# A change to a kernel

A Trainium2 kernel in raw Bass. Each change is traced through the code before it is run; then its result is given, and at the end why.

## The inputs

From the reference program:

~~~python
D_MODEL = 1024
BATCH = 1
SEQ = 256
DEPTH = 2
CHUNK = 64
Q_BLOCK = 128
N_BRANCHES = 3
BRANCH_WIDTH = 512
SB_HEADS = 8
SB_HEAD_DIM = BRANCH_WIDTH // SB_HEADS
CONV_CHANNELS = BRANCH_WIDTH
CONV_WIDTH = 31
GLA_HEADS = 4
GLA_KEY_DIM = BRANCH_WIDTH // 2
GLA_VALUE_DIM = BRANCH_WIDTH
GLA_HEAD_K = GLA_KEY_DIM // GLA_HEADS
GLA_HEAD_V = GLA_VALUE_DIM // GLA_HEADS
GLA_GATE_RANK = 16
GLA_GATE_TAU = 16.0
D_FF = 2816
NORM_EPS = 1e-6
IN_WIDTHS = (
    BRANCH_WIDTH, BRANCH_WIDTH, BRANCH_WIDTH,
    2 * CONV_CHANNELS,
    GLA_KEY_DIM, GLA_KEY_DIM, GLA_VALUE_DIM,
    GLA_VALUE_DIM,
    GLA_GATE_RANK,
    N_BRANCHES * D_MODEL,
)
IN_WIDTH = sum(IN_WIDTHS)
MEM_LEN = 256
HEAD_DIM = 64
LRU_WIDTH = 256
LRU_BLOCKS = 4
LRU_BLOCK = LRU_WIDTH // LRU_BLOCKS
CONV_WIDTH_2 = 4
LRU_C = 8.0
FOX_HEADS = 8
FOX_WIDTH = FOX_HEADS * HEAD_DIM
RET_HEADS = 4
RET_WIDTH = RET_HEADS * HEAD_DIM
MIX_WIDTH = LRU_WIDTH + FOX_WIDTH + RET_WIDTH
IN_WIDTH_2 = sum(SPLIT_SIZES)
def setup_inputs(seed=0):
    out = dict(first_inputs(seed))
    for name, value in second_inputs(seed + 1).items():
        if name != "x":
            out[name + "_2"] = value
    return out
def setup_inputs(seed=0):
    import zlib
    import numpy as np
    out = dict(_drawn_inputs(seed))
    spreads = {}
    factors = {'conv_ln_b': 2.773,
     'gla_b_alpha': 7.75,
     'post_mix_g_2': 4.241,
     'conv_b_2': 3.51,
     'b_rg_2': 8.0,
     'b_ig_2': 8.0,
     'pre_cross_g_2': 4.788,
     'post_cross_g_2': 4.456,
     'mem_norm_g_2': 2.884,
     'pre_ffn_g_2': 3.739,
     'post_ffn_g_2': 5.347}
    for name, (base, spread) in spreads.items():
        noise = np.random.default_rng([zlib.crc32(name.encode()), seed]).standard_normal(out[name].shape)
        drawn = base * np.exp(spread * noise) if base else spread * noise
        out[name] = __import__('jax').numpy.asarray(drawn.astype(out[name].dtype))
    for name, factor in factors.items():
        out[name] = (out[name] * factor).astype(out[name].dtype)
    return out
~~~

## The kernel

This version passes the check below. Parts that the changes do not touch are left out, as marked.

~~~python
from contextlib import ExitStack
import numpy as np
import concourse.bass as bass
from concourse import mybir
F32 = mybir.dt.float32
F32R = mybir.dt.float32r
I32 = mybir.dt.int32
ALU = mybir.AluOpType
ACT = mybir.ActivationFunctionType
AX = mybir.AxisListType
P = 128
DEPTH = 2
T = 256
TT = T // P
D = 1024
KD = D // P
F = 2816
FC = 256
NCHUNK = F // FC
RAW_RING = 5
HIGH_RING = 4
AHEAD = HIGH_RING - 1
PAST = HIGH_RING
EPS = 1e-6
BW = 512
# ... lines 26 to 28 left out
TAU = 16.0
# ... lines 30 to 34 left out
U_FFN = 3 * NCHUNK
# ... lines 36 to 40 left out
NARROW = {l * U_LAYER_A + U_FFN + 1: KD * RANK for l in range(DEPTH)}
# ... lines 42 to 49 left out
CONST = {}
def _constants():
    i = np.arange(P)
    parts = {
        "ident": np.eye(P),
        "ones": np.ones((P, P)),
        "tri_ge": (i[:, None] >= i[None, :]) * 1.0,
        "tri_le": (i[:, None] <= i[None, :]) * 1.0,
        "sb_keep": (i[:, None] < i[None, :]) * 1.0,
# ... lines 59 to 70 left out
    at = 0
# ... lines 72 to 76 left out
PACK_A = {"conv_w": (0, 4 * CW), "conv_b": (124, 4), "ln_g": (128, 4), "ln_b": (132, 4), "gla_g": (136, 4),
          "w_alpha": (140, 256), "b_alpha": (396, 256)}
PACK_A_W = 652
PACK_B = {"conv_w": (0, 8), "conv_b": (8, 2), "b_r": (10, 2), "b_i": (12, 2), "lam": (14, 2), "fox_b": (16, 8),
          "w_r": (24, 256), "w_i": (280, 256)}
PACK_B_W = 536
class Signals:
# ... lines 84 to 87 left out
        if stage not in self.sems:
            self.sems[stage] = self.make(stage)
        return self.sems[stage]
    def done(self, stage, step):
        steps = self.seen.setdefault((stage, self.layer), [])
        assert step not in steps, (stage, step)
        steps.append(step)
        return self._sem(stage), 1
    def after(self, stage, step, layer):
        if not self.counted:
            return self._sem(stage), layer + 1
        steps = self.counted[stage, 0]
        assert self.counted.get((stage, layer)) == steps, stage
        return self._sem(stage), layer * len(steps) + steps.index(step) + 1
# ... lines 102 to 104 left out
def _program(ctx, nc, d, out, counted):
    def sb(name, shape, dt=F32):
        return ctx.enter_context(nc.sbuf_tensor(name, shape, dt))
    def sem(name):
        return ctx.enter_context(nc.semaphore(name))
    S = Signals(sem, counted)
    done, after = S.done, S.after
    ps = ctx.enter_context(nc.psum_tensor("ps", [P, 8, 512], F32))
# ... lines 113 to 115 left out
    w_lo = sb("w_lo", [P, RAW_RING, 2048], F32R)
    w_hi = sb("w_hi", [P, HIGH_RING, 2048], F32R)
    hT_hi = sb("hT_hi", [P, KD, T], F32R)
    hT_lo = sb("hT_lo", [P, KD, T], F32R)
# ... lines 120 to 126 stand in the diff
    pack = sb("pack", [P, max(PACK_A_W, PACK_B_W)])
    stat = sb("stat", [P, 128])
    SCRATCH = 17200
    scratch = sb("scratch", [P, SCRATCH])
    def konst(name):
        at, w = CONST[name]
        return const[:, at:at + w]
    ident = konst("ident")
    def packed(table, name):
        at, w = table[name]
# ... lines 137 to 142 left out
    ss_out, bias_out, std_out, rstd_out = column(2 * TT), column(TT), column(TT), column(TT)
# ... lines 144 to 153 left out
    wide = shared(2048)
    xn = wide.rearrange("p (t n) -> p t n", t=TT)
# ... lines 156 to 159 left out
    gqk_f, gv_f, gr_f, gqT_f = a_mem(1024), a_mem(1024), a_mem(1024), a_mem(512)
# ... lines 161 to 187 left out
    fqk_f = b_mem(2048)
# ... lines 189 to 204 left out
    fl_f = b_mem(1024)
# ... lines 206 to 221 left out
    lru = [wide[:, 512 * n:512 * n + 512] for n in range(4)]
    km = xn
    cq = xn
    cqT = fqk_f.rearrange("p (c t) -> p c t", c=KD)
# ... lines 226 to 245 stand in the diff
    stored, memory_loaded = sem("stored"), sem("memory_loaded")
    pe_free = sem("pe_free")
    class Layer:
        def __init__(self, block, l):
            self.l = l
            self.b = block == "B"
            self.unit0 = l * U_LAYER_B + DEPTH * U_LAYER_A if self.b else l * U_LAYER_A
            self.sub0 = l * 3 + 3 * DEPTH if self.b else l * 3
        def unit(self, k):
            return self.unit0 + k
        def ffn(self, n):
# ... lines 257 to 262 stand in the diff
    def cross_bank(g):
        return 2 * g if g < 2 else 2 + g
    block = ctx.enter_context(nc.Block())
    @block.sync
    def _(sp):
        def unit(L, k, halves):
            u = L.unit(k)
            if u >= RAW_RING:
                sp.wait_ge(unit_done, u - RAW_RING + 1)
            for dst, src in halves:
                sp.dma_start(dst, src).then_inc(raw_landed[u % RAW_RING], 16)
        def rows(w, l, k0, n, c0, width):
            return w[bass.ds(l, 1), k0:k0 + n * P, c0:c0 + width].rearrange("o (k p) n -> p (o k) n", p=P)
        def square(L, k, w, k0, c0):
            dst = raw[:, L.unit(k) % RAW_RING, :].rearrange("p (k n) -> p k n", k=4)
            unit(L, k, [(dst[:, 2 * i:2 * i + 2, :], rows(w, L.l, k0 + 2 * P * i, 2, c0, 512)) for i in range(2)])
# ... lines 279 to 281 left out
        def gate_up(L, k, kh, wg, wu, c):
            dst = raw[:, L.unit(k) % RAW_RING, :].rearrange("p (k g n) -> p k g n", k=4, g=2)
            halves = []
# ... lines 285 to 292 left out
        def ffn(L, k0, wg, wu, wd):
            for kh in range(2):
                gate_up(L, k0 + kh, kh, wg, wu, 0)
            def chunk(c, k):
                gate_up(L, k, 0, wg, wu, c)
                gate_up(L, k + 1, 1, wg, wu, c)
                down(L, k + 2, wd, c - 1)
            for c in range(1, NCHUNK):
                chunk(c, k0 + 3 * c - 1)
            down(L, k0 + U_FFN - 1, wd, NCHUNK - 1)
# ... lines 303 to 327 left out
        for l in range(DEPTH):
# ... lines 329 to 342 left out
            for name in ("w_out_2", "w_cq_2", "w_co_2"):
                for kh in range(2):
                    for half in range(2):
                        square(L, k, d[name], 512 * kh, 512 * half)
                        k += 1
# ... lines 348 to 376 stand in the diff
        def weights(L, k):
            pe.wait_ge(low_ready, L.unit(k) + 1)
        by4 = lambda w: w.rearrange("p (k n) -> p k n", k=4)
        by2 = lambda w: w.rearrange("p (k n) -> p k n", k=2)
        hT, bT = (hT_hi, hT_lo), (bT_hi, bT_lo)
        def first(wait):
# ... lines 383 to 414 stand in the diff
                    at = (c % 2) * T + t * P
                    mm = nc.tensor.transpose(ps[:, banks + c // 2, at:at + P], src[:, t, c * P:(c + 1) * P], ident)
            return mm
        def ffn(L, n, j, k0):
            f = L.ffn(n)
            early, mid = lambda t, half: ps[:, t, :], lambda t, half: ps[:, 6 + t, :]
            acc = lambda t, half: ps[:, 2 * t + half, :]
            def gate_up(M, k):
                for kh in range(2):
                    square(M, k + kh, hT, 4 * kh, mid, kh == 0, kh == 1)
            def hidden(c):
                pe.wait_ge(hid_ready, f * NCHUNK + (c + 1))
                for i in range(2):
                    for t in range(TT):
                        mm = nc.tensor.transpose(ps[:, 4, i * T + t * P:i * T + (t + 1) * P],
                                                 hid[:, t, i * P:(i + 1) * P], ident)
                mm.then_inc(hid_turned, 1)
            def down(M, k, c, start, before=None, left=bT, tiles=(KD, KD + 1), mark=None):
                weights(M, k)
# ... lines 434 to 440 stand in the diff
            banks_free(L, j, 1)
            if n:
                memory_turn(L.l)
            square(L, k0 + 3, hT, 4, mid, False, True)
            if n:
                pe.wait_ge(*after("memory_low", "t1k1", L.l))
            down(L, k0 + 4, 0, True)
            for c in range(2, NCHUNK - 1):
                hidden(c - 1)
                gate_up(L, k0 + 3 * c - 1)
                down(L, k0 + 3 * c + 1, c - 1, False)
            end, c = k0 + U_FFN - 1, NCHUNK - 1
            hidden(c - 1)
            gate_up(L, end - 3)
            down(L, end - 1, c - 1, False, first(lambda t: hidden(c) if t else None))
            down(L, end, c, False, rows_lead(L, j + 1), hT, (0, 1), lambda t: (ffn_out, 1))
            rows_led(L, j + 1)
        def pair(n):
            return lambda t, half: ps[:, 2 * (n % 2) + t, :]
        def narrow(L, k, width, j):
            weights(L, k)
            pe.wait_ge(hT_ready, L.sub(j, 4, 4))
            high, low = split(L, k, lambda w: w[:, 0:KD * width].rearrange("p (k n) -> p k n", k=KD))
            passes = ((hT_hi, high), (hT_hi, low), (hT_lo, high))
# ... lines 465 to 591 left out
        def mixer_a(L):
            l, k = L.l, U_FFN
            evicted = list(A_CHUNKS)
            steps = {("gla_v", 1): [gla_alpha], ("gla_r", 1): [gla_decays],
                     ("conv_a", 1): [gla_updates], ("conv_g", 1): [gla_reads], ("sb_q", 0): [conv_turn],
                     ("sb_k", 0): [sb_turn_q], ("sb_k", 1): [gla_turn], ("sb_v", 0): [sb_turn_k]}
            for n, name in enumerate(evicted):
                if n < 2:
                    banks_free(L, 1, n)
                else:
# ... lines 602 to 608 stand in the diff
                        k += 1
                    for step in steps.get((name, kh), ()):
# ... lines 611 to 782 left out
        def mixer_b(L):
# ... lines 784 to 788 left out
            steps = {0: [fox_forget], 1: [fox_decay, lambda l: fox_turn(l, "q")], 2: [lambda l: fox_turn(l, "k")],
                     3: [lru_turn, lambda l: fox_logits(l, 0)], 4: [lru_gates, lambda l: fox_logits(l, 1)],
                     5: [lambda l: fox_turn_p(l, 0), ret_turn]}
            for n in range(len(chunks)):
                if n < 2:
                    banks_free(L, 0, n)
# ... lines 795 to 801 stand in the diff
                        k += 1
                for step in steps[n]:
# ... lines 804 to 815 left out
            acc = lambda half: (lambda t, _: ps[:, 2 * t + half, :])
# ... lines 817 to 830 left out
            rows_led(L, 1)
            assert k == 25
# ... lines 833 to 846 stand in the diff
                    pe.wait_ge(*after("cross_in", "q0", l))
                    pe.wait_ge(*after("memory_keys", "k1", l))
# ... lines 849 to 868 left out
            def read(g):
                pe.wait_ge(*after("cross_p", f"copied{g}", l))
                for c in range(4):
                    for m in range(2):
                        at = (2 * m + c // 2) * P
# ... lines 874 to 877 left out
            def outs_ready(kh):
                return first(lambda t: pe.wait_ge(*after("cross_out_low", f"out{2 * kh + t}", l)))
# ... lines 880 to 894 left out
                        for g in (2, 3):
                            read(g)
# ... lines 897 to 902 stand in the diff
            L = enter(Layer("A", l))
            ffn(L, 0, 0, 0)
            mixer_a(L)
            ffn(L, 1, 2, U_FFN + U_MIX_A)
        for l in range(DEPTH):
            L = enter(Layer("B", l))
# ... lines 909 to 916 stand in the diff
            u = L.unit(k)
            if u >= UNITS:
                return
            slot, cols = u % RAW_RING, slice(0, NARROW.get(u, 2048))
            act.wait_ge(raw_landed[slot], (u // RAW_RING + 1) * 32)
            if u >= HIGH_RING:
                act.wait_ge(unit_done, u - HIGH_RING + 1)
            nc.scalar.activation(w_hi[:, u % HIGH_RING, cols], raw[:, slot, cols], ACT.Copy).then_inc(high_ready, 1)
        def multiplied(L, k):
            act.wait_ge(unit_done, L.unit(k) + 1)
        def rows_of(L):
# ... lines 928 to 938 stand in the diff
                                     scale=1.0 / D).then_inc(std_ready, 1)
        def rms_ready(L, j):
            act.wait_ge(rstd_ready, L.sub(j, 2, TT))
# ... lines 942 to 961 stand in the diff
                    act.wait_ge(sq_out, L.sub(j, 4, h + 1))
                nc.scalar.activation(pairbuf[:, 512 * h:512 * h + 512], ps[:, 2 * t + h, :], ACT.Square,
                                     accum_out=ss_out[:, 2 * t + h:2 * t + h + 1]).then_inc(sq_out, 1)
            def root_mean(t):
                act.wait_ge(sq_out, L.sub(j, 4, 2 * t + 2))
                act.wait_ge(sq_bias, L.sub(j, 2, t + 1))
                nc.scalar.activation(std_out[:, t:t + 1], ss_out[:, 2 * t + 1:2 * t + 2], ACT.Sqrt,
                                     bias=bias_out[:, t:t + 1], scale=m / D).then_inc(std_out_ready, 1)
            squares(0, 0)
# ... lines 971 to 982 stand in the diff
        def ffn(L, n, j, k0):
            f = L.ffn(n)
            def silu(M, k, c, bank=6):
# ... lines 986 to 989 left out
            def hidden(c, dst=bT_hi[:, KD:KD + 2, :]):
                act.wait_ge(hid_turned, f * NCHUNK + (c + 1))
                nc.scalar.activation(dst, ps[:, 4, :].rearrange("p (i t) -> p i t", i=2),
                                     ACT.Copy).then_inc(gT_hi_ready, 1)
# ... lines 994 to 1014 left out
            end, c = k0 + U_FFN - 1, NCHUNK - 1
            hidden(c - 1)
            high(L, end - 3 + AHEAD)
            high(L, end - 2 + AHEAD)
            silu(L, end - 2, c)
            high(L, end - 1 + AHEAD)
# ... lines 1021 to 1037 stand in the diff
            return ps[:, bank:bank + 2, :].rearrange("p b (c t) -> p (b c) t", c=2)
        def gla_alpha(l):
# ... lines 1040 to 1042 left out
            nc.scalar.activation(gdec, gdec, ACT.Exp, scale=-1.0).then_inc(*done("gla_soft", "exp"))
            act.wait_ge(*after("gla_soft", "exp", l))
            nc.scalar.activation(gdec, gdec, ACT.Ln, bias=1.0).then_inc(*done("gla_soft", "ln"))
        def gla_decays(l):
            act.wait_ge(*after("gla_sums", "sums", l))
            nc.scalar.activation(gdec, ps[:, 4, :], ACT.Exp, scale=-1.0 / TAU).then_inc(*done("gla_exp", "to_end"))
            nc.scalar.activation(lam.rearrange("p c n -> p (c n)"), ps[:, 5, 0:8], ACT.Exp,
                                 scale=-1.0 / TAU).then_inc(*done("gla_exp", "chunk"))
        def gla_std(l):
            act.wait_ge(*after("gla_out", "sums", l))
            nc.scalar.activation(stdg, ssg, ACT.Sqrt, bias=EPS, scale=1.0 / P).then_inc(*done("gla_std", "std"))
        def gla_out(l):
            act.wait_ge(*after("gla_out_turned", "turned", l))
            for c in range(4):
                nc.scalar.activation(bT_hi[:, c, :], two(6)[:, c, :], ACT.Copy,
                                     scale=packed(PACK_A, "gla_g")[:, c:c + 1]).then_inc(*done("gla_out_high", f"out{c}"))
# ... lines 1059 to 1320 left out
        def cross(L):
# ... lines 1322 to 1336 left out
            def exp(g):
                t, half = g % 2, g // 2
                act.wait_ge(*after("cross_max", f"max{g}", l))
                for i in range(2):
                    nc.scalar.activation(cp[t][:, 2 * half + i, :], ps[:, 2 * t + half, i * T:(i + 1) * T], ACT.Exp,
                                         bias=cmax[:, 2 * g + i:2 * g + i + 1],
# ... lines 1343 to 1353 left out
            act.wait_ge(*after("cross_q", "t0", l))
# ... lines 1355 to 1372 left out
                    root(L, 1)
                k += 1
# ... lines 1375 to 1385 stand in the diff
        for t in range(TT):
# ... lines 1387 to 1392 stand in the diff
            high(Layer("A", 0), k)
        for at, end in ((P, at), (at + width, CONST_ARRAY.shape[1])):
            act.dma_start(const[:, at:end], d["const"][:, at:end]).then_inc(const_loaded, 16)
        for l in range(DEPTH):
# ... lines 1397 to 1399 left out
            ffn(L, 1, 2, U_FFN + U_MIX_A)
        for l in range(DEPTH):
            L = enter(Layer("B", l))
# ... lines 1403 to 1409 stand in the diff
        def flat(w):
            return w.bitcast(F32)
        def multiplied(L, k):
            dve.wait_ge(unit_done, L.unit(k) + 1)
        def weight_low(L, k):
            u = L.unit(k)
            if u >= UNITS:
                return
            slot, cols = u % RAW_RING, slice(0, NARROW.get(u, 2048))
            dve.wait_ge(high_ready, u + 1)
            V.tensor_tensor(w_lo[:, slot, cols], raw[:, slot, cols], flat(w_hi[:, u % HIGH_RING, cols]),
                            ALU.subtract).then_inc(low_ready, 1)
        def norm_in(L, j):
            for t in range(TT):
# ... lines 1424 to 1470 stand in the diff
            def hidden(c, bank=6):
                dve.wait_ge(silu_ready, f * NCHUNK + (c + 1))
                for t in range(TT):
                    up = V.scalar_tensor_tensor(hid[:, t, :], ps[:, bank + t, FC:2 * FC], rstd_in[:, t:t + 1], sil[:, t, :],
                                                ALU.mult, ALU.mult)
                up.then_inc(hid_ready, 1)
            def hidden_low(c, hi=bT_hi[:, KD:KD + 2, :], lo=bT_lo[:, KD:KD + 2, :]):
                dve.wait_ge(gT_hi_ready, f * NCHUNK + (c + 1))
                V.tensor_tensor(lo, ps[:, 4, :].rearrange("p (i t) -> p i t", i=2), flat(hi),
                                ALU.subtract).then_inc(gT_ready, 1)
            weight_low(L, k0 + 1 + AHEAD)
            norm_in(L, j)
            if n:
                memory_rows(L.l)
            hidden(0, 0)
            weight_low(L, k0 + 2 + AHEAD)
            hidden_low(0)
            if n:
                memory_low(L.l)
# ... lines 1490 to 1496 stand in the diff
                weight_low(L, k + AHEAD)
                weight_low(L, k + 1 + AHEAD)
                hidden(c)
                weight_low(L, k + 2 + AHEAD)
            end = k0 + U_FFN - 1
            hidden_low(NCHUNK - 2)
            weight_low(L, end - 3 + AHEAD)
            weight_low(L, end - 2 + AHEAD)
# ... lines 1505 to 1512 stand in the diff
            l = L.l
            multiplied(L, k)
            V.tensor_copy(lrT[0:RANK, :], ps[0:RANK, 6, 0:T]).then_inc(*done("gla_rank", "turned"))
        def gla_logits(l):
            dve.wait_ge(*after("gla_alpha", "logits", l))
            for t in range(TT):
                s = slice(t * T, (t + 1) * T)
                V.scalar_tensor_tensor(nla[:, s], ps[:, 7, s], rstd_in[:, t:t + 1], packed(PACK_A, "b_alpha"), ALU.mult,
                                       ALU.add).then_inc(*done("gla_keep", "logits" if t else "logits0"))
        def gla_keep(l):
# ... lines 1523 to 1526 left out
            V.tensor_tensor(nla, nla, gdec, ALU.add).then_inc(*done("gla_keep", "softplus"))
# ... lines 1528 to 1651 left out
        def mixer_a(L):
# ... lines 1653 to 1689 left out
            for n in range(18):
# ... lines 1691 to 1704 left out
                if n < 11:
                    some_taps()
# ... lines 1707 to 1721 stand in the diff
                V.reciprocal(rstd_mem[:, t:t + 1], std_mem[:, t:t + 1]).then_inc(*done("memory_rows", f"rstd{t}"))
                dve.wait_ge(*after("memory_rows", f"rstd{t}", l))
                V.scalar_tensor_tensor(mem_rows[:, t, :], mem_rows[:, t, :], rstd_mem[:, t:t + 1], mem_g, ALU.mult,
                                       ALU.mult).then_inc(*done("memory_rows", f"normed{t}"))
        def memory_low(l):
            for t in range(TT):
                for kh in range(2):
                    dve.wait_ge(*after("memory_high", f"t{t}k{kh}", l))
                    tiles = (slice(None), slice(4 * kh, 4 * kh + 4), slice(t * P, (t + 1) * P))
                    V.tensor_tensor(bT_lo[tiles], ps[:, 2 * t + kh, :].rearrange("p (c n) -> p c n", c=4),
                                    flat(bT_hi[tiles]), ALU.subtract).then_inc(*done("memory_low", f"t{t}k{kh}"))
        def rope_angles():
# ... lines 1734 to 1741 left out
            for name, table, quarter in (("sin", sin, 0.0), ("cos", cos, 0.25)):
                ROUND = 1.5 * 2 ** 23
                steps = [
# ... lines 1745 to 1799 left out
            then(V.tensor_tensor(acc, acc, s, ALU.mult), "half")
            then(V.scalar_tensor_tensor(lsp, acc, 2.0, lsp, ALU.mult, ALU.add), "softplus")
            then(V.tensor_scalar(lsp, lsp, -LRU_C, None, ALU.mult), "scaled")
# ... lines 1803 to 1934 left out
        def mixer_b(L):
# ... lines 1936 to 1978 left out
            ret_gated(l)
            weight_low(L, 24)
# ... lines 1981 to 1991 stand in the diff
            norm_in(L, 1)
            weight_low(L, 30)
# ... lines 1994 to 2001 left out
            def weights(g):
                dve.wait_ge(*after("cross_exp", f"g{g}h1", l))
                V.reciprocal(crd[:, 2 * g:2 * g + 2], cden[:, 2 * g:2 * g + 2]).then_inc(*done("cross_rows", f"over{g}"))
                dve.wait_ge(*after("cross_rows", f"over{g}", l))
# ... lines 2006 to 2009 left out
            def out_low(g):
                t, half = g % 2, g // 2
                dve.wait_ge(*after("cross_out_high", f"out{g}", l))
                tiles = (slice(None), slice(4 * half, 4 * half + 4), slice(t * P, (t + 1) * P))
                V.tensor_tensor(hT_lo[tiles], ps[:, cross_bank(g), :].rearrange("p (c n) -> p c n", c=4),
                                flat(hT_hi[tiles]), ALU.subtract).then_inc(*done("cross_out_low", f"out{g}"))
# ... lines 2016 to 2023 left out
            weight_low(L, 32)
            for g in range(4):
# ... lines 2026 to 2044 stand in the diff
                low(Layer("A", 0), 0, t, kh)
# ... lines 2046 to 2052 stand in the diff
            ffn(L, 0, 0, 0)
            mixer_a(L)
            ffn(L, 1, 2, U_FFN + U_MIX_A)
        for l in range(DEPTH):
            L = enter(Layer("B", l))
# ... lines 2058 to 2064 stand in the diff
_WHOLE = ["x", "ffn1_w_gate", "ffn1_w_up", "ffn1_w_down", "ffn2_w_gate", "ffn2_w_up", "ffn2_w_down", "w_in", "w_branch",
          "w_out", "w_in_2", "w_cq_2", "w_ck_2", "w_cv_2", "w_co_2", "w_out_2", "w_gate_2", "w_up_2", "w_down_2"]
def _layout(inputs):
# ... lines 2068 to 2070 left out
    gains = np.zeros((6 * DEPTH + 1, 2, D), np.float32)
# ... lines 2072 to 2081 left out
    def tiles(v):
# ... lines 2083 to 2086 left out
    def put(array, table, l, name, value):
        at, w = table[name]
# ... lines 2089 to 2119 left out
~~~

## The check

Each version is built for the chip and then run in the instruction-level simulator with its race detector on. The run must end, and the outputs must be finite and agree with the reference within bounds. A version can fail by a data race, a semaphore race, a deadlock, NaN or inf, wrong values, a read of memory that it has not written, or a refusal by the build. The simulator fills memory that was never written with NaN and refuses most reads of bytes that still belong to an earlier tile.

## Change 1, to the kernel above

~~~diff
--- before.py
+++ after.py
@@ -120,7 +120,7 @@
     bT_hi = sb("bT_hi", [P, KD + 2, T], F32R)
     bT_lo = sb("bT_lo", [P, KD + 2, T], F32R)
     fox_parts, fox_pick = sb("fox_parts", [P, T], F32R)[:, :], sb("fox_pick", [P, 8], F32R)[:, :]
-    pre_g = sb("pre_g", [P, D])
+    gains_T = sb("gains_T", [P, 2 * KD * (6 * DEPTH + 1)])
     post_g = sb("post_g", [P, D])
     rope_tables = sb("rope_tables", [P, TT * 64])
     const = sb("const", [P, CONST_ARRAY.shape[1]])
@@ -226,20 +226,21 @@
     cp = [fl_f.rearrange("p (h m) -> p h m", h=4), fpT_f.rearrange("p (h m) -> p h m", h=4)]
     cpT = [fvrT_f[:, 512 * g:512 * g + 512] for g in range(4)]
     cmax, cden, crd = column(8), column(8), column(8)
-    both_a, both_b = gr_f, fl_f
-    x_pre = fqk_f.rearrange("p (t n) -> p t n", t=TT)
+    GAIN_ROWS = 2 * KD * (6 * DEPTH + 1)
+    gain_rows = wide[:, 0:256].rearrange("p (b n) -> p b n", b=2)
     out_a = sg.rearrange("p h t n -> p (h t n)").rearrange("p (t n) -> p t n", t=TT)
     out_b = fvrT_f.rearrange("p (t n) -> p t n", t=TT)
     mem_rows, mem_g, mem_sq = merged, conv_y_f, pairbuf
     positions = ctx.enter_context(nc.sbuf_tensor("positions", [P, TT], I32))[:, :]
     raw_landed = [sem(f"raw_landed{i}") for i in range(RAW_RING)]
     high_ready, low_ready, unit_done = sem("high_ready"), sem("low_ready"), sem("unit_done")
-    pre_loaded, post_loaded, pack_loaded = sem("pre_gain_loaded"), sem("post_gain_loaded"), sem("pack_loaded")
+    gains_loaded, post_loaded, pack_loaded = sem("gains_loaded"), sem("post_gain_loaded"), sem("pack_loaded")
     ident_loaded, x_loaded = sem("ident_loaded"), [sem(f"x_loaded{t}") for t in range(TT)]
     x_ready, sq_in, std_ready, rstd_ready = sem("x_ready"), sem("sq_in"), sem("std_ready"), sem("rstd_ready")
-    h_ready, h_turned, hT_hi_ready, hT_ready = sem("h_ready"), sem("h_turned"), sem("hT_hi_ready"), sem("hT_ready")
+    x_turned, hT_hi_ready, hT_ready = sem("x_turned"), sem("hT_hi_ready"), sem("hT_ready")
+    gains_turned, gains_ready = sem("gains_turned"), sem("gains_ready")
     sq_out, sq_bias, std_out_ready, rstd_out_ready = sem("sq_out"), sem("sq_bias"), sem("std_out"), sem("rstd_out")
-    out_copied, prepared, weighted, scaled = sem("out_copied"), sem("prepared"), sem("out_weighted"), sem("out_scaled")
+    weighted = sem("out_weighted")
     ffn_out, root_loaded, const_loaded = sem("ffn_out"), sem("root_loaded"), sem("const_loaded")
     silu_ready, hid_ready, hid_turned = sem("silu_ready"), sem("hid_ready"), sem("hid_turned")
     gT_hi_ready, gT_ready = sem("gT_hi_ready"), sem("gT_ready")
@@ -257,6 +258,22 @@
             return self.l + 2 * DEPTH if self.b else self.l * 2 + n
         def sub(self, j, per, n):
             return self.sub0 * per + (per * j + n)
+    def x_is_ready(engine, L, j, t, h):
+        s = L.sub0 + j
+        if s:
+            engine.wait_ge(x_ready, 4 * (s - 1) + 2 * t + h + 1)
+        else:
+            engine.wait_ge(x_loaded[t], 16)
+    def ffn_outputs(L, n, k):
+        return lambda t, h: (unit_done, L.unit(k) + 1) if t and h else (ffn_out, 3 * L.ffn(n) + (2 * t + h + 1))
+    def mixed(L, k, stage):
+        return lambda t, h: ((unit_done, L.unit(k)) if not h else
+                             (unit_done, L.unit(k) + 1) if t else after(stage, "t0", L.l))
+    def outputs_end(L, j):
+        return L.sub0 + j == 6 * DEPTH
+    def pre_gain(L, j, c):
+        at = 2 * KD * (L.sub0 + j) + c
+        return gains_T[:, at:at + 1]
     def enter(L):
         S.layer = L.l
         return L
@@ -348,29 +365,36 @@
             assert k == U_MIX_B
             ffn(L, k, d["w_gate_2"], d["w_up_2"], d["w_down_2"])
         for t in range(TT):
-            sp.wait_ge(x_ready, 2 * 6 * DEPTH + t + 1)
-            sp.dma_start(out[0, t * P:(t + 1) * P, :], x[:, t, :]).then_inc(stored, 16)
-        sp.wait_ge(stored, 16 * TT)
+            for h in range(2):
+                sp.wait_ge(x_ready, 4 * (6 * DEPTH - 1) + 2 * t + h + 1)
+                sp.dma_start(out[0, t * P:(t + 1) * P, 512 * h:512 * h + 512],
+                             x[:, t, 512 * h:512 * h + 512]).then_inc(stored, 16)
+        sp.wait_ge(stored, 16 * 2 * TT)
     @block.tensor
     def _(pe):
         def split(L, k, view):
             u = L.unit(k)
             return view(w_hi[:, u % HIGH_RING, :]), view(w_lo[:, u % RAW_RING, :])
-        def products(left, tiles, parts, bank, start, stop, before=None, halves=1, mark=None):
+        def products(left, tiles, parts, bank, start, stop, before=None, halves=1, mark=None, before_low=None):
             hi, lo = left
             passes = ((hi, 0), (hi, 1), (lo, 0))
+            if before_low:
+                steps = [(i, n) for i in range(len(tiles)) for n in (0, 1)] + [(i, 2) for i in range(len(tiles))]
+            else:
+                steps = [(i, n) for i in range(len(tiles)) for n in range(3)]
             for t in range(TT):
                 for half in range(halves):
-                    for i, k in enumerate(tiles):
-                        if before:
+                    for i, n in steps:
+                        if before and n == 0:
                             before(t, half * len(tiles) + i)
-                        for n, (act, part) in enumerate(passes):
-                            w = parts[part][:, i, :]
-                            if halves > 1:
-                                w = w[:, 512 * half:512 * half + 512]
-                            mm = nc.tensor.matmul(bank(t, half), act[:, k, t * P:(t + 1) * P], w,
-                                                  start=start and i == 0 and n == 0,
-                                                  stop=stop and i == len(tiles) - 1 and n == 2)
+                        if before_low and n == 2:
+                            before_low(t, i)
+                        act, part = passes[n]
+                        w = parts[part][:, i, :]
+                        if halves > 1:
+                            w = w[:, 512 * half:512 * half + 512]
+                        mm = nc.tensor.matmul(bank(t, half), act[:, tiles[i], t * P:(t + 1) * P], w,
+                                              start=start and (i, n) == steps[0], stop=stop and (i, n) == steps[-1])
                     if mark and (t, half) != (TT - 1, halves - 1):
                         mm.then_inc(*mark(t))
             return mm
@@ -383,32 +407,45 @@
             return lambda t, i: wait(t) if i == 0 else None
         def left_ready(L, j, kh):
             return first(lambda t: pe.wait_ge(hT_ready, L.sub(j, 4, 2 * t + kh + 1)))
-        def rows_follow(L, j):
+        def high_ready_for(L, j, more=lambda t: None):
             def before(t, i):
-                if (t, i) in ((0, 2), (1, 0)):
-                    norm_turn(L, j, 1, t)
-                left_ready(L, j, 0)(t, i)
+                if i == 0:
+                    more(t)
+                    pe.wait_ge(hT_hi_ready, L.sub(j, 16, 8 * t + 4))
+                if (t, i) == (1, 2):
+                    norm_turn(L, j, 1, 1)
             return before
-        def square(L, k, left, first, bank, start, stop, before=None, mark=None):
+        def low_ready_for(L, j):
+            def before_low(t, i):
+                if i == 0:
+                    pe.wait_ge(hT_ready, L.sub(j, 4, 2 * t + 1))
+                if (t, i) == (0, 2):
+                    norm_turn(L, j, 1, 0)
+            return before_low
+        def square(L, k, left, first, bank, start, stop, before=None, mark=None, before_low=None):
             weights(L, k)
             products(left, range(first, first + 4), split(L, k, by4), bank, start, stop, before, 1,
-                     mark).then_inc(unit_done, 1)
+                     mark, before_low).then_inc(unit_done, 1)
+        def first_square(L, k, j, bank, start, stop, more=lambda t: None):
+            square(L, k, hT, 0, bank, start, stop, high_ready_for(L, j, more), None, low_ready_for(L, j))
         def norm_turn(L, j, t, kh):
-            pe.wait_ge(h_ready, L.sub(j, 4, 2 * t + kh + 1))
+            x_is_ready(pe, L, j, t, kh)
             for c in range(4):
                 mm = nc.tensor.transpose(ps[:, 6 - 2 * t + kh, c * P:(c + 1) * P],
-                                         xn[:, t, (4 * kh + c) * P:(4 * kh + c + 1) * P], ident)
-            mm.then_inc(h_turned, 1)
+                                         x[:, t, (4 * kh + c) * P:(4 * kh + c + 1) * P], ident)
+            mm.then_inc(x_turned, 1)
         def rows_lead(L, j, before=lambda t, i: None):
             def step(t, i):
                 before(t, i)
-                if (t, i) == (TT - 1, 3):
+                if (t, i) == (TT - 1, 3) and not outputs_end(L, j):
                     norm_turn(L, j, 0, 0)
             return step
         def rows_led(L, j):
-            norm_turn(L, j, 0, 1)
+            if not outputs_end(L, j):
+                norm_turn(L, j, 0, 1)
         def banks_free(L, j, t):
-            pe.wait_ge(out_copied, L.sub(j, 2, t + 1))
+            if L.sub0 + j:
+                x_is_ready(pe, L, j, t, 1)
         def turn(src, banks, blocks=4):
             for c in range(blocks):
                 for t in range(TT):
@@ -434,7 +471,7 @@
                 pe.wait_ge(gT_ready, f * NCHUNK + (c + 1))
                 products(left, tiles, split(L, k, by2), acc, start, mark is not None, before, 2, mark).then_inc(unit_done, 1)
             banks_free(L, j, 0)
-            square(L, k0, hT, 0, early, True, False, rows_follow(L, j))
+            first_square(L, k0, j, early, True, False)
             square(L, k0 + 1, hT, 4, early, False, True, left_ready(L, j, 1))
             square(L, k0 + 2, hT, 0, mid, True, False)
             hidden(0)
@@ -602,7 +639,10 @@
                     prev = evicted[n - 2]
                     pe.wait_ge(*after(f"{prev.split('_')[0]}_in", prev.split("_")[1], l))
                 for kh in range(2):
-                    square(L, k, hT, 4 * kh, pair(n), kh == 0, kh == 1, rows_follow(L, 1) if (n, kh) == (0, 0) else None)
+                    if (n, kh) == (0, 0):
+                        first_square(L, k, 1, pair(n), True, False)
+                    else:
+                        square(L, k, hT, 4 * kh, pair(n), kh == 0, kh == 1)
                     k += 1
                     if (n, kh) == (0, 0):
                         narrow(L, k, RANK, 1)
@@ -795,7 +835,10 @@
                 else:
                     pe.wait_ge(*after(*read[n - 2], l))
                 for kh in range(2):
-                    square(L, k, hT, 4 * kh, pair(n), kh == 0, kh == 1, rows_follow(L, 0) if (n, kh) == (0, 0) else None)
+                    if (n, kh) == (0, 0):
+                        first_square(L, k, 0, pair(n), True, False)
+                    else:
+                        square(L, k, hT, 4 * kh, pair(n), kh == 0, kh == 1)
                     k += 1
                     if (n, kh) == (0, 0):
                         narrow(L, k, 8, 0)
@@ -833,14 +876,13 @@
         def cross(L):
             l, k = L.l, 25
             acc = lambda half: (lambda t, _: ps[:, 2 * t + half, :])
-            def begin(t, i):
-                if i == 0:
-                    banks_free(L, 1, t)
-                rows_follow(L, 1)(t, i)
             for kh in range(2):
                 for half in range(2):
-                    square(L, k, hT, 4 * kh, acc(half), kh == 0, kh == 1, begin if k == 25 else left_ready(L, 1, kh),
-                           (lambda t: done("cross_q", "t0")) if kh and half else None)
+                    if (kh, half) == (0, 0):
+                        first_square(L, k, 1, acc(half), True, False, lambda t: banks_free(L, 1, t))
+                    else:
+                        square(L, k, hT, 4 * kh, acc(half), kh == 0, kh == 1, left_ready(L, 1, kh),
+                               (lambda t: done("cross_q", "t0")) if kh and half else None)
                     k += 1
             for half in range(2):
                 if half == 0:
@@ -897,6 +939,10 @@
             rows_led(L, 2)
             assert k == U_MIX_B
         pe.wait_ge(ident_loaded, 16)
+        pe.wait_ge(gains_loaded, 16 * 2)
+        nc.tensor.transpose(ps[:, 3, 0:P], gain_rows[:, 0, :], ident)
+        nc.tensor.transpose(ps[:, 3, P:GAIN_ROWS], gain_rows[0:GAIN_ROWS - P, 1, :],
+                            ident[0:GAIN_ROWS - P, 0:GAIN_ROWS - P]).then_inc(gains_turned, 1)
         for kh in range(2):
             norm_turn(Layer("A", 0), 0, 0, kh)
         for l in range(DEPTH):
@@ -909,8 +955,6 @@
             mixer_b(L)
             cross(L)
             ffn(L, 0, 2, U_MIX_B)
-        for kh in range(2):
-            norm_turn(Layer("B", DEPTH), 0, 1, kh)
     @block.scalar
     def _(act):
         def high(L, k):
@@ -928,11 +972,10 @@
             return out_b if L.b else out_a
         def norm_in(L, j):
             for t in range(TT):
-                act.wait_ge(x_ready, L.sub(j, 2, t + 1))
+                x_is_ready(act, L, j, t, 1)
                 nc.scalar.activation(rows_of(L)[:, t, :], x[:, t, :], ACT.Square,
                                      accum_out=ss_in[:, t:t + 1]).then_inc(sq_in, 1)
             gain(post_g, L.sub0 + j, 1, post_loaded)
-            gain(pre_g, L.sub0 + (j + 1), 0, pre_loaded)
             for t in range(TT):
                 act.wait_ge(sq_in, L.sub(j, 2, t + 1))
                 nc.scalar.activation(std_in[:, t:t + 1], ss_in[:, t:t + 1], ACT.Sqrt, bias=EPS,
@@ -942,20 +985,16 @@
         def gain(dst, s, side, loaded):
             act.dma_start(dst[:, :], d["gains"][bass.ds(s, 1), side, :].partition_broadcast(P)).then_inc(loaded, 16)
         def turned(L, j, t, kh):
-            act.wait_ge(h_turned, L.sub(j, 4, 2 * t + kh + 1))
-            nc.scalar.activation(hT_hi[:, 4 * kh:4 * kh + 4, t * P:(t + 1) * P],
-                                 ps[:, 6 - 2 * t + kh, :].rearrange("p (c n) -> p c n", c=4),
-                                 ACT.Copy).then_inc(hT_hi_ready, 1)
+            act.wait_ge(x_turned, L.sub(j, 4, 2 * t + kh + 1))
+            for c in range(4):
+                nc.scalar.activation(hT_hi[:, 4 * kh + c, t * P:(t + 1) * P], ps[:, 6 - 2 * t + kh, c * P:(c + 1) * P],
+                                     ACT.Copy, scale=pre_gain(L, j, 4 * kh + c)).then_inc(hT_hi_ready, 1)
         def root(L, j):
             act.wait_ge(ident_loaded, 16)
             nc.scalar.activation(root_warm, ident[:, 0:1], ACT.Sqrt).then_inc(root_loaded, 1)
             act.wait_ge(root_loaded, L.sub(j, 1, 1))
         def norm_out(L, j, last, complete, half):
             m = 4.0 if half else 1.0
-            def over(t):
-                act.wait_ge(rstd_out_ready, L.sub(j, 2, t + 1))
-                nc.scalar.activation(rows_of(L)[:, t, :].rearrange("p (h n) -> p h n", h=2), ps[:, 2 * t:2 * t + 2, :],
-                                     ACT.Copy, scale=rstd_out[:, t:t + 1]).then_inc(out_copied, 1)
             def squares(t, h):
                 act.wait_ge(*complete(t, h))
                 if t:
@@ -971,12 +1010,14 @@
             squares(0, 1)
             root_mean(0)
             squares(1, 0)
-            over(0)
+            if outputs_end(L, j + 1):
+                squares(1, 1)
+                root_mean(1)
+                return
             turned(L, j + 1, 0, 0)
             squares(1, 1)
             root_mean(1)
             turned(L, j + 1, 0, 1)
-            over(1)
             turned(L, j + 1, 1, 0)
             high(L, last + PAST)
             turned(L, j + 1, 1, 1)
@@ -1021,17 +1062,13 @@
             hidden(c, hT_hi[:, 0:2, :])
             root(L, j)
             high(L, end + AHEAD)
-            norm_out(L, j, end, lambda t, h: (unit_done, L.unit(end) + 1) if t and h else (ffn_out, f * 3 + (2 * t + h + 1)),
-                     not L.b)
+            norm_out(L, j, end, ffn_outputs(L, n, end), not L.b)
         def copy(dst, src, stage, step, scale=1.0, func=ACT.Copy):
             nc.scalar.activation(dst, src, func, scale=scale).then_inc(*done(stage, step))
         def rows(dst, src, stage, step, func=ACT.Copy):
             for t in range(TT):
                 last = nc.scalar.activation(dst[:, t, :], src[:, t, :], func, scale=rstd_in[:, t:t + 1])
             last.then_inc(*done(stage, step))
-        def mixed(L, k, stage):
-            return lambda t, h: ((unit_done, L.unit(k)) if not h else
-                                 (unit_done, L.unit(k) + 1) if t else after(stage, "t0", L.l))
         def chunk_rows(n):
             return ps[:, 2 * (n % 2):2 * (n % 2) + 2, :]
         def two(bank):
@@ -1375,11 +1412,11 @@
             norm_out(L, 1, k - 1, mixed(L, k - 1, "cross_half"), False)
         enter(Layer("A", 0))
         act.dma_start(const[:, 0:P], d["const"][:, 0:P]).then_inc(ident_loaded, 16)
+        rows_of_gains = d["gains"].rearrange("s g (k p) -> (s g k) p", p=P)
+        for b, (r, end) in enumerate(((0, P), (P, GAIN_ROWS))):
+            act.dma_start(gain_rows[0:end - r, b, :], rows_of_gains[r:end, :]).then_inc(gains_loaded, 16)
         for t in range(TT):
             act.dma_start(x[:, t, :], d["x"][0, t * P:(t + 1) * P, :]).then_inc(x_loaded[t], 16)
-            if t == 0:
-                gain(pre_g, 0, 0, pre_loaded)
-        nc.scalar.sem_inc(out_copied, TT)
         act.dma_start(positions, d["positions"][:, :]).then_inc(const_loaded, 16)
         at, width = CONST["inv_freq"]
         act.dma_start(const[:, at:at + width], d["const"][:, at:at + width]).then_inc(const_loaded, 16)
@@ -1387,6 +1424,8 @@
             high(Layer("A", 0), t)
             if t:
                 rope()
+            else:
+                act.wait_ge(gains_ready, 1)
             for kh in range(2):
                 turned(Layer("A", 0), 0, t, kh)
         for k in range(TT, AHEAD + 1):
@@ -1403,7 +1442,6 @@
             mixer_b(L)
             cross(L)
             ffn(L, 0, 2, U_MIX_B)
-        act.wait_ge(pre_loaded, 16 * (6 * DEPTH + 1))
     @block.vector
     def _(dve):
         V = nc.vector
@@ -1424,47 +1462,60 @@
                 dve.wait_ge(std_ready, L.sub(j, 2, t + 1))
                 V.reciprocal(rstd_in[:, t:t + 1], std_in[:, t:t + 1]).then_inc(rstd_ready, 1)
             dve.wait_ge(rstd_ready, L.sub(j, 2, TT))
-        def prepare(L, j):
-            dve.wait_ge(post_loaded, L.sub(j, 16, 16))
-            dve.wait_ge(pre_loaded, L.sub(j, 16, 32))
-            V.tensor_tensor(both_b if L.b else both_a, post_g[:, :], pre_g[:, :], ALU.mult).then_inc(prepared, 1)
-            for t in range(TT):
-                dve.wait_ge(x_ready, L.sub(j, 2, t + 1))
-                V.tensor_tensor(x_pre[:, t, :], x[:, t, :], pre_g[:, :], ALU.mult).then_inc(prepared, 1)
         def low(L, j, t, kh):
-            dve.wait_ge(hT_hi_ready, L.sub(j, 4, 2 * t + kh + 1))
-            tiles = (slice(None), slice(4 * kh, 4 * kh + 4), slice(t * P, (t + 1) * P))
-            V.tensor_tensor(hT_lo[tiles], ps[:, 6 - 2 * t + kh, :].rearrange("p (c n) -> p c n", c=4),
-                            flat(hT_hi[tiles]), ALU.subtract).then_inc(hT_ready, 1)
-        def norm_out(L, j, last, half):
+            for c in range(4 * kh, 4 * kh + 4):
+                tile = hT_hi[:, c, t * P:(t + 1) * P]
+                dve.wait_ge(hT_hi_ready, L.sub(j, 16, 8 * t + c + 1))
+                turned_low = V.scalar_tensor_tensor(hT_lo[:, c, t * P:(t + 1) * P],
+                                                    ps[:, 6 - 2 * t + kh, (c % 4) * P:(c % 4 + 1) * P],
+                                                    pre_gain(L, j, c), flat(tile), ALU.mult, ALU.subtract)
+            turned_low.then_inc(hT_ready, 1)
+        def norm_out(L, j, last, complete, half, early):
             m = 4.0 if half else 1.0
-            rows, both_g = (out_b, both_b) if L.b else (out_a, both_a)
-            dve.wait_ge(prepared, L.sub(j, 3, 3))
-            for t in range(TT):
-                for h in range(2):
-                    dve.wait_ge(sq_out, L.sub(j, 4, 2 * t + h + 1))
-                    if h == 0:
-                        V.tensor_scalar(bias_out[:, t:t + 1], ss_out[:, 2 * t:2 * t + 1], m / D, m * EPS, ALU.mult,
-                                        ALU.add).then_inc(sq_bias, 1)
-                    cols = slice(512 * h, 512 * h + 512)
-                    V.tensor_tensor(xn[:, t, cols], ps[:, 2 * t + h, :], both_g[:, cols], ALU.mult).then_inc(weighted, 1)
-                    if (t, h) == (1, 0):
-                        low(L, j + 1, 0, 0)
+            order = ((0, 0), (1, 0), (0, 1), (1, 1)) if early else ((0, 0), (0, 1), (1, 0), (1, 1))
+            cols = lambda h: slice(512 * h, 512 * h + 512)
+            def weigh(t, h):
+                dve.wait_ge(*complete(t, h))
+                V.tensor_tensor(xn[:, t, cols(h)], ps[:, 2 * t + h, :], post_g[:, cols(h)], ALU.mult).then_inc(weighted, 1)
+            def bias(t):
+                dve.wait_ge(sq_out, L.sub(j, 4, 2 * t + 1))
+                V.tensor_scalar(bias_out[:, t:t + 1], ss_out[:, 2 * t:2 * t + 1], m / D, m * EPS, ALU.mult,
+                                ALU.add).then_inc(sq_bias, 1)
+            def scale(t):
                 dve.wait_ge(std_out_ready, L.sub(j, 2, t + 1))
                 V.reciprocal(rstd_out[:, t:t + 1], std_out[:, t:t + 1]).then_inc(rstd_out_ready, 1)
+            def add(t, h):
                 dve.wait_ge(rstd_out_ready, L.sub(j, 2, t + 1))
-                for kh in range(2):
-                    cols = slice(512 * kh, 512 * kh + 512)
-                    dve.wait_ge(weighted, L.sub(j, 4, 2 * t + kh + 1))
-                    V.scalar_tensor_tensor(xn[:, t, cols], xn[:, t, cols], rstd_out[:, t:t + 1], x_pre[:, t, cols], ALU.mult,
-                                           ALU.add).then_inc(h_ready, 1)
-            for t, kh in ((0, 1), (1, 0), (1, 1)):
-                low(L, j + 1, t, kh)
-            for t in range(TT):
-                dve.wait_ge(out_copied, L.sub(j, 2, 2 + t + 1))
-                V.tensor_tensor(rows[:, t, :], rows[:, t, :], post_g[:, :], ALU.mult).then_inc(scaled, 1)
-                dve.wait_ge(scaled, L.sub(j, 2, t + 1))
-                V.tensor_tensor(x[:, t, :], x[:, t, :], rows[:, t, :], ALU.add).then_inc(x_ready, 1)
+                dve.wait_ge(weighted, L.sub(j, 4, order.index((t, h)) + 1))
+                V.scalar_tensor_tensor(x[:, t, cols(h)], xn[:, t, cols(h)], rstd_out[:, t:t + 1], x[:, t, cols(h)], ALU.mult,
+                                       ALU.add).then_inc(x_ready, 1)
+            dve.wait_ge(post_loaded, L.sub(j, 16, 16))
+            weigh(0, 0)
+            if early:
+                weigh(1, 0)
+            bias(0)
+            weigh(0, 1)
+            scale(0)
+            add(0, 0)
+            add(0, 1)
+            if not early:
+                weigh(1, 0)
+            bias(1)
+            if outputs_end(L, j + 1):
+                weigh(1, 1)
+                scale(1)
+                add(1, 0)
+                add(1, 1)
+                return
+            low(L, j + 1, 0, 0)
+            weigh(1, 1)
+            scale(1)
+            add(1, 0)
+            add(1, 1)
+            low(L, j + 1, 0, 1)
+            low(L, j + 1, 1, 0)
+            low(L, j + 1, 1, 1)
+            weight_low(L, last + AHEAD)
             weight_low(L, last + PAST)
         def ffn(L, n, j, k0):
             f = L.ffn(n)
@@ -1490,7 +1541,6 @@
             weight_low(L, k0 + 3 + AHEAD)
             hidden(1)
             weight_low(L, k0 + 4 + AHEAD)
-            prepare(L, j)
             for c in range(2, NCHUNK - 1):
                 k = k0 + 3 * c - 1
                 hidden_low(c - 1)
@@ -1505,8 +1555,7 @@
             hidden(NCHUNK - 1)
             weight_low(L, end - 1 + AHEAD)
             hidden_low(NCHUNK - 1, hT_hi[:, 0:2, :], hT_lo[:, 0:2, :])
-            weight_low(L, end + AHEAD)
-            norm_out(L, j, end, not L.b)
+            norm_out(L, j, end, ffn_outputs(L, n, end), not L.b, False)
         def two(bank):
             return ps[:, bank:bank + 2, :].rearrange("p b (c t) -> p (b c) t", c=2)
         def gla_rank_rows(L, k):
@@ -1707,15 +1756,13 @@
                 if n == 12:
                     conv_centre(l)
                     conv_normed(l)
-                if n == 13:
-                    prepare(L, 1)
             assert taps[0] >= CW
             k += 18
             weight_low(L, k + AHEAD)
             merged_low(l, 1)
-            for n in range(1, 4):
+            for n in range(1, 3):
                 weight_low(L, k + n + AHEAD)
-            norm_out(L, 1, k + 3, False)
+            norm_out(L, 1, k + 3, mixed(L, k + 3, "mix_a_out"), False, True)
         def memory_rows(l):
             for t in range(TT):
                 dve.wait_ge(*after("memory_std", f"std{t}", l))
@@ -1981,11 +2028,9 @@
             ret_low(l)
             fox_low(l, 3)
             weight_low(L, 25)
-            prepare(L, 0)
             weight_low(L, 26)
-            weight_low(L, 27)
             dve.wait_ge(*after("memory_keys", "k1", l))
-            norm_out(L, 0, 24, False)
+            norm_out(L, 0, 24, mixed(L, 24, "mix_b_out"), False, True)
         def cross(L):
             l = L.l
             weight_low(L, 29)
@@ -2026,19 +2071,14 @@
                 out_low(g)
             for k in (33, 34):
                 weight_low(L, k)
-            prepare(L, 1)
-            weight_low(L, 35)
-            norm_out(L, 1, 32, False)
+            norm_out(L, 1, 32, mixed(L, 32, "cross_half"), False, True)
         enter(Layer("A", 0))
         V.memset(uT[:, :, 0:CPAD], 0.0).then_inc(*done("start", "pad"))
-        dve.wait_ge(x_loaded[0], 16)
         dve.wait_ge(*after("start", "pad", 0))
-        dve.wait_ge(pre_loaded, 16)
+        dve.wait_ge(gains_turned, 1)
+        V.tensor_copy(gains_T[:, :], ps[:, 3, 0:GAIN_ROWS]).then_inc(gains_ready, 1)
+        dve.wait_ge(gains_ready, 1)
         for t in range(TT):
-            dve.wait_ge(x_loaded[t], 16)
-            for kh in range(2):
-                cols = slice(512 * kh, 512 * kh + 512)
-                V.tensor_tensor(xn[:, t, cols], x[:, t, cols], pre_g[:, cols], ALU.mult).then_inc(h_ready, 1)
             if t:
                 rope_angles()
             for kh in range(2):
@@ -2046,7 +2086,6 @@
             weight_low(Layer("A", 0), t)
         for k in range(TT, AHEAD + 1):
             weight_low(Layer("A", 0), k)
-        V.sem_inc(x_ready, TT)
         dve.wait_ge(const_loaded, 16 * 4)
         for l in range(DEPTH):
             L = enter(Layer("A", l))
@@ -2058,7 +2097,6 @@
             mixer_b(L)
             cross(L)
             ffn(L, 0, 2, U_MIX_B)
-        dve.wait_ge(hT_ready, 4 * (6 * DEPTH + 1))
     return S.seen
 TURN = (6.28125, 0.0019350051879882812, 2 * np.pi - 6.28125 - 0.0019350051879882812)
 PI_BELOW = 3.1415925
~~~

### Trace

1. Hunks in order.
- `pre_g` [P,1024] becomes `gains_T` [P,208]; `gain_rows` views `wide[:, 0:256]`; `both_*` and `x_pre` go.
- Semaphores: `gains_loaded`, `gains_turned`, `gains_ready`, `x_turned` are new; `h_ready`, `out_copied`, `prepared`, `scaled` go.
- Helpers `x_is_ready`, `ffn_outputs`, `mixed`, `outputs_end`, `pre_gain`.
- SP stores four halves, waiting on `x_ready`.
- PE: `products` gains `before_low`; `first_square`; `norm_turn` transposes `x` into bank `6-2t+kh`; `banks_free` waits on `x_ready`; gains are transposed into bank 3.
- ACT: `turned` makes four scaled copies; `over` goes; gains DMA.
- DVE: `prepare` goes; `low` is four `scalar_tensor_tensor`; `norm_out` is rewritten with `weigh`, `bias`, `scale`, `add`; some `weight_low` calls move into it.

2. Gains. `gains` is (13,2,1024), so `(s g k) p` has 13·2·8 = 208 rows = `GAIN_ROWS`. The DMAs write `gain_rows[0:128,0]` and `[0:80,1]`. PE waits `gains_loaded` 32 and transposes to `ps[:,3,0:128]` and `ps[:,3,128:208]`, 208 ≤ 512 columns. The second reads only 80 written partitions. `pre_gain` column 16s+c is side 0, tile c; the largest used is 16·11+7 = 183. DVE copies after `gains_turned`; ACT waits `gains_ready` at t=0, DVE waits its own. The first `weigh` overwrites `wide` only after a whole FFN, far behind `gains_turned`. Bank 3 is next written by `down`, behind `gT_ready`, which DVE raises after its own `gains_ready` wait. These places close.

3. `x_ready` counts. Each `norm_out` adds 4, in order (0,0),(0,1),(1,0),(1,1). For s=1, (t,h)=(0,0) needs 1 and (1,1) needs 4; the final stores need 45..48 = 4·12. `hT_hi_ready` is 16 per sub: `low` waits 8t+c+1, `high_ready_for` waits 8t+4, matching the `turned` order. `hT_ready` stays at 4 per sub, so `narrow` and `left_ready` keep their values.

4. Accumulation flags. With `before_low`, steps run (0,0),(0,1)…(3,1),(0,2)…(3,2); `start` falls on (0,0), per t and bank. Low tiles are read only after `hT_ready` 2t+1. The flags are as before.

5. Deadlock at the seam? PE in `first_square`, t=0: waits `hT_hi_ready` 4, `hT_ready` 1, then `norm_turn(1,0)` needs `add(1,0)`. DVE reaches it through `low(0,0)`, `weigh(1,1)`, `scale(1)`, which needs ACT `root_mean(1)`; ACT runs `turned(0,0)`, `squares(1,1)`, `root_mean(1)` with no dependence on t=1 turns. PE t=1 waits `hT_hi_ready` 12, from `turned(1,0)`, available after that turn. `norm_turn(1,1)` comes at (1,2), `hT_ready` 3 from `low(1,0)`. The moved `weight_low(L, last + AHEAD)` serves unit k0+2 of the next sub, after `low(1,1)`, which needs only unit k0. No cycle appears in the printed lines.

6. The new `weigh` against ACT's `squares`. The old DVE code ran `dve.wait_ge(sq_out, L.sub(j, 4, 2 * t + h + 1))` before each read of `ps[:, 2 * t + h, :]`, so DVE read a bank only after ACT's Square of that bank completed. That wait went with the removed block. The new `weigh` has only `dve.wait_ge(*complete(t, h))`, the same condition as `act.wait_ge(*complete(t, h))` in `squares`. Does anything else order the two reads?
- First FFN, s=0, f=0. `complete(0,0)` is `ffn_out` ≥ 1. ACT arrives from `root` and `high(L, end + AHEAD)`; DVE arrives from `hidden_low` and `post_loaded` ≥ 16. Both are released by the same matmul.
- ACT reads `ps[:, 0, :]`, DVE reads `ps[:, 0, :]`, all 128 partitions each. `weigh(0, 0)` comes before `bias(0)`, the first `sq_out` wait, so DVE has not waited for ACT. `squares(0,0)` waits on no `weighted` value in the printed lines.
- (0,1): DVE knows only `sq_out` ≥ 1; `squares(0,1)` and `weigh(0,1)` both read bank 1 after `ffn_out` ≥ 2.
- (1,0): DVE knows `sq_out` ≥ 2 through `scale(0)`; bank 2's Square is number 3.
- (1,1): `bias(1)` gives `sq_out` ≥ 3; bank 3's Square is number 4, and `scale(1)` comes after `weigh(1,1)`.
All four banks have an ACT read and a DVE read that nothing orders. The Trainium skill, "PSUM — Partial Sum Buffer", states that two engines on one bank × quadrant collide, a ScalarE read with a VectorE read included, and that colliding readers get wrong data. This is a PSUM bank conflict, repeated in all 12 subs.

7. Per-tile `low` against `turned`. The old `low` waited for the single copy of the whole bank. Now, at the start with s=0, t=0, kh=0: DVE waits `hT_hi_ready` ≥ 1 and reads `ps[:, 6, 0:128]`. ACT's copies c=1..3 read `ps[:, 6, 128:512]` back to back, with no wait on DVE. DVE's read at c=0 is ordered after ACT's c=0 only. The same skill page says disjoint columns of one bank × quadrant still collide. So bank 6 has unordered ACT and DVE reads in the prologue, before the pairs of step 6.

8. Reuse of banks by PE. `banks_free(t)` waits `add(t,1)`: `add` waited `weighted` for both halves or follows that wait, and `rstd_out` follows `sq_out` 2t+2, so banks 2t and 2t+1 are free. `norm_turn(1,0)` writes bank 4 and (1,1) bank 5, as before. `norm_turn(0,0)` into bank 6 is gated by `add(0,0)`, which follows DVE's `hidden`. Those writes are ordered.

9. SBUF pairs. `add` writes `x` in place; PE's transposes of the previous `x` completed long before, through `x_turned` and the matmul chain; ACT's `norm_in` read is covered by `std_ready`. `weigh` writes `xn`, aliased by `km`, `cq`, `lru`; in `mixer_b` the `memory_keys` wait is kept; the cross readers are in lines left out. `post_g` is reloaded in `norm_in` after `x_is_ready(act, …, 1, 1)`, which follows every `weigh`. The early `weigh(1,0)` waits `unit_done` ≥ unit(k), which covers unit k-1, the unit that stops half 0.

10. Operands. `low` takes one PSUM tensor, one SBUF tensor and a pointer scalar from partition 0. The scaled Copy into F32R takes a [P,1] fp32 column written in step 2. SBUF use shrinks by about 3 KiB per partition. Values: hi = rounded(g·x), lo = g·x − hi, with `rstd_in` applied later, so the arithmetic is unchanged.

11. Weighing. Counts, flags, gains and operands hold, and no deadlock shows. The faults are the unordered ACT/DVE reads of one PSUM bank: first bank 6 in the prologue (step 7, disjoint columns), and likewise banks 7, 4 and 5 there, then banks 0–3 in the first `norm_out` (step 6, same bytes). The missing order is structural, present on every schedule. Both are read against read, so the values stay right if the detector does not count reader pairs; the skill counts them as a collision. Forecast: a PSUM bank conflict reported as a data race.

Verdict before the run: it fails with a data race (chance of passing: 30 in 100).

### Result

The version failed with a data race.

~~~text
PsumBankConflict: PSUM bank conflict (core 0): DVE READ(ps) and the earlier Activation READ(ps) both use PSUM bank 6, partitions 0-31, and nothing orders them: the earlier instruction is Activation instruction #12 and engine DVE is only synchronized with Activation instructions through #9.
Prior Instruction I-11576 : ACT Activation out=[dt.float32r@hT_hi_set+768:[[2048, 128], [1, 128]]] in=[dt.float32@ps_set+3456:[[4096, 128], [1, 128]], 0, dt.float32@gains_T_set+3:[[208, 128], [1, 1]], 0] func=ActivationFunctionType.Copy  update:S[hT_hi_ready]++1
Current Instruction I-14116 : DVE TensorScalarPtr wait:S[hT_hi_ready]>=1 out=[dt.float32r@hT_lo_set:[[2048, 128], [1, 128]]] in=[dt.float32@ps_set+3072:[[4096, 128], [1, 128]], dt.float32@gains_T_set:[[208, 128], [1, 1]], dt.float32@hT_hi_set:[[2048, 128], [1, 128]]] op0=AluOpType.mult reverse0=False op1=AluOpType.subtract reverse1=False apply_transpose=False is_tensor_scalar_addr=False is_scalar_tensor_tensor=True is_tensor_tensor_scan=False negate_second_output=False 
~~~

## Trying a fix

Step 7: DVE I-14116 waits `hT_hi_ready`>=1, yet ACT I-11576, Activation #12 (c=3), reads bank 6 too; DVE is synchronized through #9. Step 6 names the same slip on banks 0-3; a `sq_out` wait there needs `bias(0)` before `weigh(1, 0)`, else deadlock.

~~~diff
--- before.py
+++ after.py
@@ -1464,7 +1464,7 @@
             dve.wait_ge(rstd_ready, L.sub(j, 2, TT))
         def low(L, j, t, kh):
+            dve.wait_ge(hT_hi_ready, L.sub(j, 16, 8 * t + 4 * kh + 4))
             for c in range(4 * kh, 4 * kh + 4):
                 tile = hT_hi[:, c, t * P:(t + 1) * P]
-                dve.wait_ge(hT_hi_ready, L.sub(j, 16, 8 * t + c + 1))
                 turned_low = V.scalar_tensor_tensor(hT_lo[:, c, t * P:(t + 1) * P],
                                                     ps[:, 6 - 2 * t + kh, (c % 4) * P:(c % 4 + 1) * P],
@@ -1477,4 +1477,5 @@
             def weigh(t, h):
                 dve.wait_ge(*complete(t, h))
+                dve.wait_ge(sq_out, L.sub(j, 4, 2 * t + h + 1))
                 V.tensor_tensor(xn[:, t, cols(h)], ps[:, 2 * t + h, :], post_g[:, cols(h)], ALU.mult).then_inc(weighted, 1)
             def bias(t):
@@ -1492,7 +1493,7 @@
             dve.wait_ge(post_loaded, L.sub(j, 16, 16))
             weigh(0, 0)
+            bias(0)
             if early:
                 weigh(1, 0)
-            bias(0)
             weigh(0, 1)
             scale(0)
~~~

DVE now reads each bank after ACT's last read of it: all four copies in `low`, the matching Square in `weigh`. The early `weigh(1, 0)` needs `sq_out` 3, behind `root_mean(0)`, which needs only `bias(0)` and `sq_out` 2, so no cycle forms. Counts and space stay. The risk is a hidden fault in left-out readers of `wide` or of the renamed semaphores; passing is more likely than not. Chance of passing: 77 in 100.

The patched version passed the check.

The pass confirms that the three hunks together satisfy the detector and leave no deadlock; the patched version was not run on a chip, and no hunk was run alone. It cures the fault. It gives up the overlap of `low` with ACT's copies of the same bank, and the early `weigh(1, 0)` now follows `root_mean(0)`. The kept `complete(t, h)` wait is redundant behind `sq_out`. The risk that the try named, a fault in left-out readers, did not show in the run; those lines are not printed, so it cannot be checked here by reading.

## Why change 1 failed

The rule is in the message and in the Trainium skill, "PSUM — Partial Sum Buffer": two engines on one bank × quadrant must be ordered, reads against reads and disjoint columns included. On the chip, overlapping readers raise `PSUM_COLLISION` and mostly get wrong data. Before the change `low` waited for ACT's single copy of the whole bank, and the DVE reads in `norm_out` waited for `sq_out`.

The trace in hindsight. Step 7 decided it. The result settles step 11's doubt: the detector counts read against read on one bank, at disjoint columns too. The second fault, step 6's `weigh` against `squares` on banks 0 to 3, was not reached by the failing run. The patched version does not have it, because `weigh` waits on `sq_out` at `2 * t + h + 1`. Whether it alone fails was not run; likely it does. Step 6 goes too far for one bank when it extends the fault to all 12 subs. In the six subs with `early` set (`mixer_a`, `mixer_b` and `cross`, two layers each), `weigh(1, 0)` came before `bias(0)`. There `squares(1, 0)` follows `root_mean(0)`, which waits for the `sq_bias` that `bias(0)` raises, so the two reads of bank 2 were ordered. Step 10's "the arithmetic is unchanged" holds only up to rounding: the old code added `x_pre` to a product that held both gains, and the new code forms `x` first and multiplies the sum by the pre gain. Step 9 rested on left-out lines for the cross readers of `xn`, and step 5's seam partly on left-out callers.

To carry over. Any two accesses by different engines to one PSUM bank × quadrant need an order, in either direction, reads against reads and disjoint columns included. When one engine's access is split into several instructions with a count each, check what orders each of them against the second engine's accesses: the count for the columns that the second engine reads does not order it against the instructions that follow.
